# A change to a kernel

A Trainium2 kernel in Tile. Each change is traced through the code before it is run; then its result is given, and at the end why.

## The inputs

From the reference program:

~~~python
D_MODEL = 1024
BATCH = 1
SEQ = 256
DEPTH = 1
ATTN_HEADS = 8
ATTN_HEAD_DIM = 64
ATTN_WIDTH = ATTN_HEADS * ATTN_HEAD_DIM
MOBA_BLOCK = 256
MOBA_TOPK = 3
MOBA_Q_BLOCK = 64
REL_BUCKETS = 32
REL_MAX_DISTANCE = 128
DN_HEADS = 4
DN_HEAD_K = 128
DN_HEAD_V = 128
DN_QK_WIDTH = DN_HEADS * DN_HEAD_K
DN_V_WIDTH = DN_HEADS * DN_HEAD_V
DN_CONV_WIDTH = 4
DN_CONV_CH = 2 * DN_QK_WIDTH + DN_V_WIDTH
DN_CHUNK = 64
D_MIX = ATTN_WIDTH + DN_V_WIDTH
IN_COLS = 4 * ATTN_WIDTH + DN_CONV_CH + DN_V_WIDTH + 2 * DN_HEADS
EPS = 1e-6
kernel_name = "hymba_moba_gated_deltanet_layer"
_drawn_inputs = setup_inputs
def setup_inputs(seed: int = 0) -> dict:
    key = jax.random.key(seed)
    ks = jax.random.split(key, 12)
    f32 = jnp.float32
    x = jax.random.normal(ks[0], (BATCH, SEQ, D_MODEL), f32)
    rel_bias = 0.5 * jax.random.normal(ks[1], (REL_BUCKETS, ATTN_HEADS), f32)
    norm_w = 1.0 + 0.02 * jax.random.normal(ks[2], (DEPTH, D_MODEL), f32)
    w_in = jax.random.normal(ks[3], (DEPTH, D_MODEL, IN_COLS), f32) * D_MODEL ** -0.5
    q_norm_w = 1.0 + 0.02 * jax.random.normal(ks[4], (DEPTH, ATTN_HEAD_DIM), f32)
    k_norm_w = 1.0 + 0.02 * jax.random.normal(ks[5], (DEPTH, ATTN_HEAD_DIM), f32)
    conv_w = jax.random.normal(ks[6], (DEPTH, DN_CONV_WIDTH, DN_CONV_CH), f32) * DN_CONV_WIDTH ** -0.5
    a_log = jnp.log(jax.random.uniform(ks[7], (DEPTH, DN_HEADS), f32, minval=1.0, maxval=16.0))
    dt = jnp.exp(jax.random.uniform(ks[8], (DEPTH, DN_HEADS), f32,
                                    minval=math.log(1e-3), maxval=math.log(1e-1)))
    dt_bias = dt + jnp.log(-jnp.expm1(-dt))
    dn_norm_w = 1.0 + 0.02 * jax.random.normal(ks[9], (DEPTH, DN_HEAD_V), f32)
    w_out = jax.random.normal(ks[10], (DEPTH, D_MIX, D_MODEL), f32) * D_MIX ** -0.5
    return {"x": x, "rel_bias": rel_bias, "norm_w": norm_w, "w_in": w_in,
            "q_norm_w": q_norm_w, "k_norm_w": k_norm_w, "conv_w": conv_w,
            "a_log": a_log, "dt_bias": dt_bias, "dn_norm_w": dn_norm_w, "w_out": w_out}
def setup_inputs(seed=0):
    import zlib
    import numpy as np
    out = dict(_drawn_inputs(seed))
    spreads = {}
    factors = {'norm_w': 4.033, 'q_norm_w': 8.0, 'k_norm_w': 8.0, 'dn_norm_w': 19.623, 'rel_bias': 5.633}
    for name, (base, spread) in spreads.items():
        noise = np.random.default_rng([zlib.crc32(name.encode()), seed]).standard_normal(out[name].shape)
        drawn = base * np.exp(spread * noise) if base else spread * noise
        out[name] = __import__('jax').numpy.asarray(drawn.astype(out[name].dtype))
    for name, factor in factors.items():
        out[name] = (out[name] * factor).astype(out[name].dtype)
    return out
~~~

## The kernel

This version passes the check below. Parts that the changes do not touch are left out, as marked.

~~~python
import math
from contextlib import ExitStack
import concourse.bass as bass
import concourse.tile as tile
from concourse import mybir
from concourse._compat import with_exitstack
F32 = mybir.dt.float32
F32R = mybir.dt.float32r
AF = mybir.ActivationFunctionType
ALU = mybir.AluOpType
AX = mybir.AxisListType
P = 128
S = 256
D = 1024
KT = 8
AH = 8
AD = 64
DH = 4
DK = 128
EPS = 1e-6
NEG = -1e30
ZC = 520
C_ID, C_MN, C_U, C_ND = range(4)
# ... lines 24 to 58 stand in the diff
    rp = ctx.enter_context(tc.tile_pool(name="rp", bufs=2))
    pp = ctx.enter_context(tc.tile_pool(name="pp", bufs=1, space=bass.MemoryType.PSUM))
    dr = ctx.enter_context(tc.tile_pool(name="dr", bufs=1, space=bass.MemoryType.DRAM))
    def new(shape, name, dt=F32):
        return cp.tile(shape, dt, name=name, tag=name)
    def rot(shape, name, tag, bufs=2, dt=F32):
        return rp.tile(shape, dt, name=name, tag=tag, bufs=bufs)
# ... lines 66 to 91 stand in the diff
    def after(a, b):
        tc.add_manual_dep(a.ins, b.ins.name, nosync, reason="activation table order")
# ... lines 94 to 96 left out
    def act(*a, **k):
        i = after(ACT.activation(*a, **k), table[0])
        group.append(i)
        return i
# ... lines 101 to 107 left out
        POOL.tensor_tensor(out=y, in0=m, in1=mhalf.to_broadcast(list(m.shape)), op=ALU.pow)
# ... lines 109 to 111 left out
    POOL.memset(mhalf, -0.5)
    for _ in range(NWARM):
        PE.matmul(psum[7][:, :P], lhsT=ones, rhs=ones, start=True, stop=True)
# ... lines 115 to 120 stand in the diff
    U = cs[:, C_U, :]
# ... lines 122 to 128 stand in the diff
        return [slice(0, n)] if i else [slice(0, S), slice(S, n)]
    def load():
        if len(raws) < len(chunks):
            name, src, n = chunks[len(raws)]
            t = wp.tile([P, WB], F32, name=f"wr_{name}", tag="wr", bufs=4)
# ... lines 134 to 136 left out
    def split():
        if len(halves) < len(chunks):
            name, _, n = chunks[len(halves)]
# ... lines 140 to 147 left out
    def chunk(i):
        while len(raws) < min(i + LD, len(chunks)):
            load()
        while len(halves) < min(i + LS, len(chunks)):
            split()
        return halves[i]
# ... lines 154 to 159 left out
    xh = new([P, KT, S], "xh", F32R)
    xl = new([P, KT, S], "xl", F32R)
    yh = new([P, 8, S], "yh", F32R)
    yl = new([P, 8, S], "yl", F32R)
    rtok = new([P, 2], "rtok")
    rhalf = new([P, 2], "rhalf")
    emt = new([P, 2], "emt")
    rbc = new([P, S], "rbc")
    zd = new([P, 2, 512], "zd")
    bt = new([P, 4, 2], "bt")
# ... lines 170 to 172 left out
    eD = new([P, 8], "eD")
# ... lines 174 to 176 left out
    LT = new([P, 8, P], "LT")
    aT = new([P, 8, P], "aT")
    ktok = new([P, DH, P], "ktok")
    vt = new([P, DH, 2, P], "vt")
    eq = new([P, DH, 2], "eq")
    cv = new([P, DH, 2], "cv")
# ... lines 183 to 193 stand in the diff
    T = new([P, AH, S], "T")
    qkw = new([P, 1], "qkw")
    def gemm(ps, xs, w, k, c, cols, first, last):
        xa, xb = (t[:, k, c * P:(c + 1) * P] for t in xs)
        wh, wl = w
        PE.matmul(ps, lhsT=xa, rhs=wh[:, cols], start=first, stop=False)
        PE.matmul(ps, lhsT=xb, rhs=wh[:, cols], start=False, stop=False)
        PE.matmul(ps, lhsT=xa, rhs=wl[:, cols], start=False, stop=last)
    def two(t):
        return t.rearrange("p (c d) -> p c d", c=2)
# ... lines 204 to 206 left out
        DVE.scalar_tensor_tensor(out=xl[:, k, :], in0=x[:, k, :], scalar=w, in1=xh[:, k, :].bitcast(F32),
                                 op0=ALU.mult, op1=ALU.subtract)
    def norm():
        ps = yield from grab1()
        for i in range(4):
            sq = rot([P, 2, S], f"sq{i}", "k2", 4)
# ... lines 213 to 220 left out
        sq = sqs[0]
        DVE.tensor_tensor(out=sq[:, 0, :], in0=sq[:, 0, :], in1=sq[:, 1, :], op=ALU.add)
        yield W_NORM
        for c in range(2):
            PE.matmul(ps[:, c:c + 1], lhsT=sqs[0][:, 0, c * P:(c + 1) * P], rhs=ones[:, 0:1], start=True, stop=True)
        m = new([P, 2], "mtok")
# ... lines 227 to 234 stand in the diff
                      stop=True)
        ACT.copy(rbc, ps[:, S:])
        free.append(ps)
# ... lines 238 to 240 left out
    def gates(zb):
        while "rtok" not in done:
            yield
        ba = new([P, 2, 8], "ba")
        for c in range(2):
            ACT.activation(ba[:, c, :], zb[2][:, c * S:c * S + 8], AF.Copy, scale=rtok[:, c:c + 1])
        for c in range(2):
            ACT.activation(zd[:, c, 0:248], zb[2][:, c * S + 8:(c + 1) * S], AF.Copy, scale=rtok[:, c:c + 1])
            ACT.activation(zd[:, c, 248:512], zb[c][:, 0:264], AF.Copy, scale=rtok[:, c:c + 1])
# ... lines 250 to 281 stand in the diff
        PE.matmul(gp[:, 0:8], lhsT=U, rhs=g8, start=True, stop=True)
        PE.matmul(gp[:, 8:16], lhsT=ones, rhs=g8, start=True, stop=True)
        DVE.tensor_copy(G, gp[:, 0:8])
        act(eG, G, AF.Exp)
        DVE.tensor_tensor(out=eD, in0=gp[:, 8:16], in1=G, op=ALU.subtract)
        act(eD, eD, AF.Exp)
        DVE.tensor_scalar(out=neG, in0=eG, scalar1=-1.0, scalar2=None, op0=ALU.mult)
# ... lines 289 to 305 left out
    def bias():
# ... lines 307 to 310 left out
        nc.gpsimd.dma_start(rbt[0:32, :], rb)
        yield 8
        b = yield from grab()
        PE.matmul(b[0:8, :384], lhsT=rbt, rhs=oht, start=True, stop=True)
# ... lines 315 to 325 stand in the diff
        a = rot([P, S], f"cv{n}", "cv", CVB)
        src = rot([P, S], f"un{n}", "xr", 2)
        DVE.tensor_tensor(out=src, in0=ps[:, :S], in1=rbc, op=ALU.mult)
        free.append(ps)
# ... lines 330 to 342 left out
    def prep(hp, n, ps):
# ... lines 344 to 347 left out
        heads = (hp, hp + 1)
        hs = slice(hp, hp + 2)
        ss = rot([P, 2, 4], f"ss{hp}", "ss")
        for h in heads:
# ... lines 352 to 356 left out
            for j in range(4):
                jk = rot([P, P], f"js{h}{j}", "jk")
                ACT.activation(jk, t[:, j * P:(j + 1) * P], AF.Square, accum_out=ss[:, h - hp, j:j + 1])
            ACT.copy(ktok[:, h, :], t[:, 0:P])
            free.append(t)
# ... lines 362 to 377 stand in the diff
            kk = yield from grab()
            for c in range(2):
                PE.matmul(kk[:, c * S:(c + 1) * S], lhsT=kq[h][:, 0, c * P:(c + 1) * P],
                          rhs=kq[h][:, 0:2, c * P:(c + 1) * P], start=True, stop=True)
            for c in range(2):
                u = 2 * h + c
                DVE.scalar_tensor_tensor(out=LT[:, u, :], in0=kk[:, c * S:c * S + P], scalar=sj[:, h - hp, c:c + 1],
                                         in1=E[:, u, :], op0=ALU.mult, op1=ALU.mult)
            for c in range(2):
                u = 2 * h + c
                DVE.scalar_tensor_tensor(out=aT[:, u, :], in0=kk[:, c * S + P:(c + 1) * S],
# ... lines 389 to 395 stand in the diff
                PE.transpose(t[:, c * P:(c + 1) * P], vc[h][:, c * P:(c + 1) * P], ident)
            for c in range(2):
# ... lines 398 to 491 stand in the diff
            yield
        b = yield from grab()
        pA, pB, pC, pD = (b[:, i * P:(i + 1) * P] for i in range(4))
        PE.matmul(pA, lhsT=MT[:, u0, :], rhs=vt[:, h, 0, :], start=True, stop=True)
# ... lines 496 to 498 left out
        DVE.tensor_scalar(out=v0, in0=pA, scalar1=cv[:, h, 0:1], scalar2=None, op0=ALU.mult)
        yield W_SC
        PE.matmul(pB, lhsT=ktok[:, h, :], rhs=v0d, start=True, stop=True)
        PE.matmul(pC, lhsT=aT[:, u0, :], rhs=v0, start=True, stop=True)
# ... lines 503 to 513 left out
        PE.matmul(pA, lhsT=kq[h][:, 0, P:], rhs=S0, start=True, stop=True)
        PE.matmul(pD, lhsT=kq[h][:, 1, P:], rhs=S0, start=True, stop=True)
        r1 = rot([P, P], f"r1{h}", "r1")
        DVE.scalar_tensor_tensor(out=r1, in0=pA, scalar=neG[:, u1:u1 + 1], in1=vt[:, h, 1, :],
                                 op0=ALU.mult, op1=ALU.add)
        qs = rot([P, P], f"qs{h}", "qs")
        ACT.mul(qs, pD, eG[:, u1:u1 + 1])
        yield W_SC
        PE.matmul(pB, lhsT=MT[:, u1, :], rhs=r1, start=True, stop=True)
# ... lines 523 to 525 left out
        PE.matmul(pC, lhsT=aT[:, u1, :], rhs=v1, start=True, stop=True)
        DVE.tensor_tensor(out=o[:, 1, :], in0=pC, in1=qs, op=ALU.add)
        sumsq(1)
        DVE.scalar_tensor_tensor(out=so, in0=so, scalar=1.0 / DK, in1=eq[:, h, :], op0=ALU.mult, op1=ALU.add)
# ... lines 530 to 538 left out
        ACT.activation(yh[:, 4 + h, :], b[:, 0:S], AF.Copy, scale=pr[:, P_DNW:P_DNW + 1])
        DVE.scalar_tensor_tensor(out=yl[:, 4 + h, :], in0=b[:, 0:S], scalar=pr[:, P_DNW:P_DNW + 1],
                                 in1=yh[:, 4 + h, :].bitcast(F32), op0=ALU.mult, op1=ALU.subtract)
# ... lines 542 to 633 stand in the diff
        def dn(ps, w, wk, k, first, last):
            PE.matmul(ps, lhsT=w[0][:, wk], rhs=xh[:, k, :], start=first, stop=False)
            PE.matmul(ps, lhsT=w[0][:, wk], rhs=xl[:, k, :], start=False, stop=False)
            PE.matmul(ps, lhsT=w[1][:, wk], rhs=xh[:, k, :], start=False, stop=last)
        zb = []
        for _ in range(3):
# ... lines 640 to 654 left out
        for n in range(12):
            w = chunk(8 + n)
            ps = yield from grab1()
# ... lines 658 to 661 left out
            if n % 6 == 5:
                start(f"prep{n // 3 - 1}", prep(n // 3 - 1, n, ps))
            else:
                early.append((n, ps))
# ... lines 666 to 674 stand in the diff
                    n += 1
# ... lines 676 to 742 stand in the diff
        return free.pop(0)
    DVE.scalar_tensor_tensor(out=qkw, in0=pr[:, P_QW:P_QW + 1], scalar=AD ** -0.5, in1=pr[:, P_KW:P_KW + 1],
                             op0=ALU.mult, op1=ALU.mult)
    for n, _ in enumerate(products()):
# ... lines 747 to 749 left out
def _constants(np):
    i = np.arange(P)
    cst = np.zeros((P, 4, P), np.float32)
# ... lines 753 to 765 left out
    oneh = (np.arange(33)[:, None] == bk[None, :]).astype(np.float32)
    return cst, oneh
def kernel(x, rel_bias, norm_w, w_in, q_norm_w, k_norm_w, conv_w, a_log, dt_bias, dn_norm_w, w_out):
# ... lines 769 to 772 left out
    x, rel_bias, norm_w, w_in, q_norm_w, k_norm_w, conv_w, a_log, dt_bias, dn_norm_w, w_out = (
        np.asarray(a) for a in (x, rel_bias, norm_w, w_in, q_norm_w, k_norm_w, conv_w, a_log, dt_bias, dn_norm_w, w_out))
    w3 = w_in[0].reshape(KT, P, -1)
# ... lines 776 to 783 stand in the diff
    cw = conv_w[0]
    cidx = [(512, 0, 1024)[w] + 128 * h for h in range(DH) for w in range(3)]
    par = f(np.concatenate(
        [norm_w[0].reshape(KT, P).T]
        + [cw[:, o:o + 128].T for o in cidx]
        + [dn_norm_w[0][:, None], np.tile(q_norm_w[0], 2)[:, None], np.tile(k_norm_w[0], 2)[:, None],
           np.tile(a_log[0][None], (P, 1)), np.tile(dt_bias[0][None], (P, 1)),
# ... lines 791 to 803 stand in the diff
~~~

## The check

Each version is built for the chip and then run in the instruction-level simulator with its race detector on. The run must end, and the outputs must be finite and agree with the reference within bounds. A version can fail by a data race, a semaphore race, a deadlock, NaN or inf, wrong values, a read of memory that it has not written, or a refusal by the build. The simulator fills memory that was never written with NaN and refuses most reads of bytes that still belong to an earlier tile. Tile gives a tile its slot at its first write; tiles of one tag take their slots in the order in which the code first writes them, while other ready work may be reordered; a deadlock over slots is found when the kernel is built.

## Change 1, to the kernel above

~~~diff
--- before.py
+++ after.py
@@ -24,35 +24,18 @@
 P_NW, P_CW, P_DNW, P_QW, P_KW, P_AL, P_DT, P_HF = 0, 8, 56, 57, 58, 59, 63, 67
 P_COLS = 68
 CSK, SQA, PY, PN, CVB, PW, W_NORM2, NS, NWARM = 7, (0, 1, 2, 3), (), (), 5, (), 3, 5, 7
-LD, LS, PRI = 7, 4, 100
+TP, SP_ = 1, 0
+LD, LS, PRI, REP = 7, 4, 100, 16
 OUTS = ((0, 2), (0, 0), (1, 2), (1, 0), (0, 3), (1, 3), (0, 1), (1, 1))
-WAITS = {
-    ("attention", 0): 1, ("attention", 1): 1, ("attention", 2): 4, ("attention", 3): 1, ("attention", 4): 6,
-    ("attention", 5): 1, ("attention", 6): 1, ("attention", 7): 1, ("attention", 8): 4, ("base0", 0): 1,
-    ("base0", 1): 47, ("base0", 2): 2, ("base0", 3): 2, ("base0", 4): 6, ("base0", 5): 4, ("base0", 6): 1,
-    ("base0", 7): 2, ("base0", 8): 1, ("base1", 0): 1, ("base1", 1): 29, ("base1", 2): 1, ("base1", 3): 3,
-    ("base1", 4): 1, ("base1", 5): 1, ("base1", 6): 9, ("base1", 7): 2, ("base1", 8): 1, ("bias", 0): 5,
-    ("bias", 1): 1, ("gates", 0): 1, ("gates", 1): 17, ("gates", 2): 2, ("gates", 3): 1, ("head0", 0): 4,
-    ("head0", 1): 2, ("head0", 2): 1, ("head1", 0): 1, ("head1", 1): 3, ("head1", 2): 18, ("head2", 0): 1,
-    ("head2", 1): 3, ("head2", 2): 1, ("head3", 0): 1, ("head3", 1): 4, ("head3", 2): 2, ("head4", 0): 1,
-    ("head4", 1): 14, ("head4", 2): 6, ("head5", 0): 1, ("head5", 1): 24, ("head5", 2): 2, ("head6", 0): 1,
-    ("head6", 1): 24, ("head6", 2): 3, ("head7", 0): 1, ("head7", 1): 23, ("head7", 2): 7, ("heads00", 0): 4,
-    ("heads00", 1): 5, ("heads01", 0): 7, ("heads01", 1): 1, ("heads10", 0): 1, ("heads10", 1): 8,
-    ("heads11", 0): 1, ("heads11", 1): 7, ("norm", 0): 1, ("norm", 1): 4, ("norm", 2): 3, ("prep0", 0): 1,
-    ("prep0", 1): 5, ("prep0", 2): 3, ("prep0", 3): 1, ("prep0", 4): 1, ("prep0", 5): 1, ("prep0", 6): 1,
-    ("prep0", 7): 1, ("prep0", 8): 9, ("prep2", 0): 1, ("prep2", 1): 1, ("prep2", 2): 13, ("prep2", 3): 2,
-    ("prep2", 4): 1, ("prep2", 5): 1, ("prep2", 6): 1, ("prep2", 7): 1, ("prep2", 8): 10, ("scan0", 0): 1,
-    ("scan0", 1): 12, ("scan0", 2): 1, ("scan0", 3): 13, ("scan0", 4): 9, ("scan0", 5): 21, ("scan1", 0): 1,
-    ("scan1", 1): 3, ("scan1", 2): 1, ("scan1", 3): 3, ("scan1", 4): 1, ("scan1", 5): 3, ("scan2", 0): 12,
-    ("scan2", 1): 1, ("scan2", 2): 1, ("scan2", 3): 2, ("scan2", 4): 2, ("scan2", 5): 5, ("scan3", 0): 1,
-    ("scan3", 1): 22, ("scan3", 2): 6, ("scan3", 3): 14, ("scan3", 4): 1, ("scan3", 5): 5,
+AT = {
 }
-SEGS = (2, 0, 1, 3)
-W_NORM, W_BA, W_PREP, W_BASE, W_LV, W_SC, W_Y, W_QK, W_SM, W_PT, W_HD, NH = 7, 16, 4, 34, 2, 3, 5, 6, 2, 2, 3, 4
+SEGS = (0, 1, 2, 3)
+W_NORM, W_BA, W_PREP, W_BASE, W_LV, W_SC, W_Y, W_QK, W_SM, W_PT, W_HD, NP = 7, 16, 4, 34, 2, 3, 5, 6, 2, 2, 3, 2
 @with_exitstack
-def tile_hymba_layer(ctx: ExitStack, tc: tile.TileContext, xt, wz, wdn, wat, wout, rb, cst, oneh, out):
+def tile_hymba_layer(ctx: ExitStack, tc: tile.TileContext, xt, xr, wz, wdn, wqkv, wza, wout, rb, cst, oneh, out):
     nc = tc.nc
     PE, ACT, DVE, POOL = nc.tensor, nc.scalar, nc.vector, nc.gpsimd
+    TINY, SUB = (POOL if t else DVE for t in (TP, SP_))
     ctx.enter_context(tc.manual_schedule(engines={mybir.EngineType.PE}))
     cp = ctx.enter_context(tc.tile_pool(name="cp", bufs=1))
     wp = ctx.enter_context(tc.tile_pool(name="wp", bufs=4))
@@ -66,26 +49,24 @@
     psum = [pp.tile([P, 512], F32, name=f"ps{i}", tag=f"ps{i}") for i in range(8)]
     free = list(psum)
     done = {"scan": 0, "att": 0, "T": 0, "vz": 0}
-    streams = []
+    streams, now = [], [0]
     keep = [2]
     def grab():
         while len(free) <= keep[0]:
             yield
         return free.pop(0)
     def start(name, gen, wait=1):
-        streams.append([gen, WAITS.get((name, 0), wait), name, 0])
+        streams.append([gen, AT.get((name, 0), now[0] + wait), name, 0])
     def advance():
+        now[0] += 1
         for s in list(streams):
-            s[1] -= 1
-            if s[1] <= 0:
+            if s[1] <= now[0]:
                 try:
                     with tc.high_priority(PRI):
                         w = next(s[0])
-                    if w is None:
-                        s[1] = 1
-                    else:
+                    if w is not None:
                         s[3] += 1
-                        s[1] = WAITS.get((s[2], s[3]), w)
+                        s[1] = AT.get((s[2], s[3]), now[0] + w)
                 except StopIteration:
                     streams.remove(s)
     nosync = mybir.DependencyInfo(mybir.DependencyClass.NoSync, mybir.DependencyReason.DATA)
@@ -115,6 +96,7 @@
     px = new([P, P_COLS + KT * S], "px")
     pr = px[:, 0:P_COLS]
     x = px[:, P_COLS:].rearrange("p (k s) -> p k s", k=KT)
+    xres = px[:, P_COLS:].rearrange("p (c d) -> p c d", c=2)
     cs = new([P, 3, P], "cs")
     cs2 = pr[:, P_HF:P_HF + 1]
     ident = cs[:, C_ID, :]
@@ -122,7 +104,8 @@
     WB = 1024
     chunks = ([(f"z{i}", wz[i], ZC) for i in range(KT)]
               + [(f"d{i}", wdn[i], 1024) for i in range(12)]
-              + [(f"a{s}{i}", wat[4 * s + i], 1024) for hf in range(2) for s in SEGS for i in (2 * hf, 2 * hf + 1)]
+              + [(f"a{s}{i}", wqkv[4 * s + i], 1024) if s < 3 else (f"a{s}{i}", wza[i], 1024)
+                 for s in SEGS for i in range(4)]
               + [(f"o{mh}{n}", wout[4 * mh + n], 1024) for mh, n in OUTS])
     raws, halves = [], []
     def parts(i, n):
@@ -183,11 +166,11 @@
     cvd = new([P, DH, 2], "cvd")
     M = new([64, 8, 64], "M")
     MT = new([P, 8, P], "MT")
-    Mts = [new([P, 4, 32], f"Mt{g}") for g in range(2)]
+    Mt = new([P, 320], "Mt")
     for t in (M, MT):
         POOL.memset(t, 0.0)
-    for t in Mts:
-        nc.gpsimd.dma_start(t, cst[:, C_ND, :])
+    for g in range(2):
+        nc.gpsimd.dma_start(Mt[:, 160 * g:160 * g + P], cst[:, C_ND, :])
     qT = new([P, 4, S], "qT")
     kT = new([P, 4, S], "kT")
     V = new([P, 2, 512], "V")
@@ -227,8 +210,8 @@
         DVE.tensor_scalar(out=m, in0=ps[:, 0:2], scalar1=1.0 / D, scalar2=EPS, op0=ALU.mult, op1=ALU.add)
         rsqrt(rtok, m)
         done["rtok"] = 1
-        DVE.tensor_scalar(out=rhalf, in0=rtok, scalar1=0.5, scalar2=None, op0=ALU.mult)
-        DVE.tensor_scalar(out=emt, in0=m, scalar1=EPS, scalar2=None, op0=ALU.mult)
+        POOL.tensor_scalar(out=rhalf, in0=rtok, scalar1=0.5, scalar2=None, op0=ALU.mult)
+        POOL.tensor_scalar(out=emt, in0=m, scalar1=EPS, scalar2=None, op0=ALU.mult)
         yield W_NORM2
         for c in range(2):
             PE.matmul(ps[:, S + c * P:S + (c + 1) * P], lhsT=rtok[:, c:c + 1].to_broadcast([P, P]), rhs=ident, start=True,
@@ -250,32 +233,35 @@
         free.extend(zb)
         beta = new([P, 2, 4], "beta")
         act(beta, ba[:, :, 0:4], AF.Exp, scale=-1.0)
-        DVE.tensor_scalar(out=beta, in0=beta, scalar1=1.0, scalar2=None, op0=ALU.add)
-        DVE.reciprocal(beta, beta)
+        TINY.tensor_scalar(out=beta, in0=beta, scalar1=1.0, scalar2=None, op0=ALU.add)
         eal = new([P, 4], "eal")
         act(eal, pr[:, P_AL:P_AL + 4], AF.Exp)
+        TINY.tensor_scalar(out=eal, in0=eal, scalar1=-1.0, scalar2=None, op0=ALU.mult)
         xa = new([P, 2, 4], "xa")
-        DVE.tensor_tensor(out=xa, in0=ba[:, :, 4:8], in1=pr[:, P_DT:P_DT + 4].unsqueeze(1).to_broadcast([P, 2, 4]),
-                          op=ALU.add)
+        TINY.tensor_tensor(out=xa, in0=ba[:, :, 4:8], in1=pr[:, P_DT:P_DT + 4].unsqueeze(1).to_broadcast([P, 2, 4]),
+                           op=ALU.add)
         ab = new([P, 2, 4], "ab")
-        DVE.scalar_tensor_tensor(out=ab, in0=xa, scalar=-1.0, in1=xa, op0=ALU.mult, op1=ALU.max)
+        TINY.tensor_scalar(out=ab, in0=xa, scalar1=0.0, scalar2=None, op0=ALU.abs_max)
         ea = new([P, 2, 4], "ea")
         act(ea, ab, AF.Exp, scale=-1.0)
         ua = new([P, 2, 4], "ua")
-        DVE.tensor_scalar(out=ua, in0=ea, scalar1=1.0, scalar2=None, op0=ALU.add)
+        TINY.tensor_scalar(out=ua, in0=ea, scalar1=1.0, scalar2=None, op0=ALU.add)
         ln1 = new([P, 2, 4], "ln1")
         act(ln1, ua, AF.Ln)
         rs1 = new([P, 2, 4], "rs1")
-        DVE.scalar_tensor_tensor(out=rs1, in0=ua, scalar=1.0, in1=ea, op0=ALU.subtract, op1=ALU.subtract)
+        TINY.tensor_scalar(out=rs1, in0=ua, scalar1=1.0, scalar2=None, op0=ALU.subtract)
+        TINY.tensor_tensor(out=rs1, in0=rs1, in1=ea, op=ALU.subtract)
         DVE.reciprocal(ua, ua)
-        DVE.tensor_tensor(out=rs1, in0=rs1, in1=ua, op=ALU.mult)
-        DVE.tensor_tensor(out=ln1, in0=ln1, in1=rs1, op=ALU.subtract)
-        DVE.scalar_tensor_tensor(out=ln1, in0=xa, scalar=0.0, in1=ln1, op0=ALU.max, op1=ALU.add)
+        DVE.reciprocal(beta, beta)
+        TINY.tensor_tensor(out=rs1, in0=rs1, in1=ua, op=ALU.mult)
+        TINY.tensor_scalar(out=xa, in0=xa, scalar1=0.0, scalar2=None, op0=ALU.max)
+        TINY.tensor_tensor(out=rs1, in0=xa, in1=rs1, op=ALU.subtract)
+        TINY.tensor_tensor(out=ln1, in0=ln1, in1=rs1, op=ALU.add)
         g = new([P, 4, 2], "g")
-        DVE.scalar_tensor_tensor(out=g.rearrange("p h c -> p c h"), in0=ln1, scalar=-1.0,
-                                 in1=eal.unsqueeze(1).to_broadcast([P, 2, 4]), op0=ALU.mult, op1=ALU.mult)
+        TINY.tensor_tensor(out=g.rearrange("p h c -> p c h"), in0=ln1, in1=eal.unsqueeze(1).to_broadcast([P, 2, 4]),
+                           op=ALU.mult)
         g8 = g.rearrange("p h c -> p (h c)")
-        DVE.tensor_copy(bt.rearrange("p h c -> p c h"), beta)
+        TINY.tensor_copy(bt.rearrange("p h c -> p c h"), beta)
         yield W_BA
         gp = yield from grab()
         gb = yield from grab()
@@ -315,11 +301,11 @@
         brow = rot([8, 384], "brow", "k2", 4)
         ACT.copy(brow, b[0:8, :384])
         free.append(b)
-        bd = dr.tile([32, 8, 384], F32, name="bd")
-        nc.gpsimd.dma_start(bd.rearrange("r h m -> h r m"), brow.unsqueeze(1).to_broadcast([8, 32, 384]))
-        for i in range(4):
-            nc.gpsimd.dma_start(T[32 * i:32 * i + 32], bass.AP(tensor=bd.tensor, offset=bd.offset + 127 - 32 * i,
-                                                               ap=[[8 * 384 - 1, 32], [384, AH], [1, S]]))
+        bd = dr.tile([REP, 8, 384], F32, name="bd")
+        nc.sync.dma_start(bd.rearrange("r h m -> h r m"), brow.unsqueeze(1).to_broadcast([8, REP, 384]))
+        for i in range(P // REP):
+            nc.sync.dma_start(T[REP * i:REP * (i + 1)], bass.AP(tensor=bd.tensor, offset=bd.offset + 127 - REP * i,
+                                                                ap=[[8 * 384 - 1, REP], [384, AH], [1, S]]))
     def conv(n, ps):
         h, w = n // 3, n % 3
         o = P_CW + 4 * n
@@ -362,16 +348,16 @@
             yield 1
         sk = rot([P, 4], f"sk{hp}", "sk")
         sk2 = sk.rearrange("p (h c) -> p h c", c=2)
-        DVE.tensor_scalar(out=sk2, in0=ss[:, :, 0:2], scalar1=EPS, scalar2=None, op0=ALU.add)
-        DVE.tensor_scalar(out=eq[:, hs, :], in0=ss[:, :, 2:4], scalar1=EPS, scalar2=EPS * DK, op0=ALU.add, op1=ALU.mult)
+        TINY.tensor_scalar(out=sk2, in0=ss[:, :, 0:2], scalar1=EPS, scalar2=None, op0=ALU.add)
+        TINY.tensor_scalar(out=eq[:, hs, :], in0=ss[:, :, 2:4], scalar1=EPS, scalar2=EPS * DK, op0=ALU.add, op1=ALU.mult)
         rk = rot([P, 2, 2], f"rk{hp}", "rk")
         rsqrt(rk.rearrange("p h c -> p (h c)"), sk)
-        DVE.tensor_tensor(out=cv[:, hs, :], in0=rk, in1=bt[:, hs, :], op=ALU.mult)
+        TINY.tensor_tensor(out=cv[:, hs, :], in0=rk, in1=bt[:, hs, :], op=ALU.mult)
         sj = rot([P, 2, 2], f"sj{hp}", "sj")
-        DVE.tensor_tensor(out=sj, in0=cv[:, hs, :], in1=rk, op=ALU.mult)
+        TINY.tensor_tensor(out=sj, in0=cv[:, hs, :], in1=rk, op=ALU.mult)
         irk = rot([P, 2, 2], f"irk{hp}", "irk")
-        DVE.tensor_tensor(out=irk, in0=rk, in1=sk2, op=ALU.mult)
-        DVE.tensor_tensor(out=cvd[:, hs, :], in0=sj, in1=eD[:, 2 * hp:2 * hp + 4].rearrange("p (h c) -> p h c", c=2),
+        TINY.tensor_tensor(out=irk, in0=rk, in1=sk2, op=ALU.mult)
+        TINY.tensor_tensor(out=cvd[:, hs, :], in0=sj, in1=eD[:, 2 * hp:2 * hp + 4].rearrange("p (h c) -> p h c", c=2),
                           op=ALU.mult)
         yield 2
         for h in heads:
@@ -389,7 +375,8 @@
                                          scalar=rk[:, h - hp, c:c + 1], in1=E[:, u, :], op0=ALU.mult, op1=ALU.mult)
             free.append(kk)
             yield 1
-        start(f"base{hp // 2}", base(hp // 2))
+        if hp == 2:
+            start("base", base())
         for h in heads:
             t = yield from grab()
             for c in range(2):
@@ -398,94 +385,93 @@
                 ACT.mul(vt[:, h, c, :], t[:, c * P:(c + 1) * P], irk[:, h - hp, c:c + 1])
             free.append(t)
             yield 1
-    def base(gq):
-        us = slice(4 * gq, 4 * gq + 4)
-        pk = rot([P, 16, 4], f"pk{gq}", "pk")
+    def base():
+        pk = rot([P, 16, 8], "pk", "pk", 1)
         for q in range(4):
             r = slice(32 * q, 32 * q + 32)
-            DVE.scalar_tensor_tensor(out=pk[r].rearrange("p i u -> p u i"), in0=LT[r, us, 32 * q + 16:32 * q + 32],
-                                     scalar=cs2[r, 0:1], in1=LT[r, us, 32 * q:32 * q + 16], op0=ALU.mult, op1=ALU.add)
-        Lb = rot([P, 16, 32], f"Lb{gq}", "Lb", 1)
-        DVE.transpose(Lb, pk.unsqueeze(3).to_broadcast([P, 16, 4, 8]))
-        Mt = Mts[gq]
-        tm = rot([P, 4, 16], f"tm{gq}", "tm")
+            DVE.scalar_tensor_tensor(out=pk[r].rearrange("p i u -> p u i"), in0=LT[r, :, 32 * q + 16:32 * q + 32],
+                                     scalar=cs2[r, 0:1], in1=LT[r, :, 32 * q:32 * q + 16], op0=ALU.mult, op1=ALU.add)
+        Lb = rot([P, 16, 64], "Lb", "Lb", 1)
+        DVE.transpose(Lb, pk.unsqueeze(3).to_broadcast([P, 16, 8, 8]))
+        tm = rot([P, 8, 16], "tm", "tm", 1)
         def ap(t, offset, *dims):
             return bass.AP(tensor=t.tensor, offset=t.offset + offset, ap=[list(t.ap[0])] + [list(d) for d in dims])
         for r in range(15):
             w, nc_ = 15 - r, r // 8 + 1
-            t = ap(tm, 0, (32, 2), (16, nc_), (1, w))
-            m = ap(Mt, r + 1, (80, 2), (32, nc_), (1, w))
-            DVE.tensor_tensor(out=t, in0=ap(Lb, 32 * (r + 1) + r, (16, 2), (0, nc_), (32, w)),
-                              in1=ap(Mt, r, (80, 2), (32, nc_), (0, w)), op=ALU.mult)
-            DVE.tensor_tensor(out=m, in0=m, in1=t, op=ALU.subtract)
-        Mp = rot([P, 4, 4, 8], f"Mp{gq}", "Mp")
-        DVE.transpose(Mp.rearrange("p u c g -> p c u g"), Mt)
+            t = ap(tm, 0, (32, 4), (16, nc_), (1, w))
+            m = ap(Mt, r + 1, (80, 4), (32, nc_), (1, w))
+            SUB.tensor_tensor(out=t, in0=ap(Lb, 64 * (r + 1) + r, (16, 4), (0, nc_), (64, w)),
+                              in1=ap(Mt, r, (80, 4), (32, nc_), (0, w)), op=ALU.mult)
+            SUB.tensor_tensor(out=m, in0=m, in1=t, op=ALU.subtract)
+        Mp = rot([P, 8, 4, 8], "Mp", "Mp", 1)
+        for g in range(2):
+            DVE.transpose(Mp[:, 4 * g:4 * g + 4].rearrange("p u c g -> p c u g"),
+                          Mt[:, 160 * g:160 * g + P].rearrange("p (c i) -> p c i", c=4))
         Mp = Mp.rearrange("p u c g -> p u (c g)")
         for q in range(4):
             r = slice(32 * q, 32 * q + 32)
-            DVE.transpose(MT[r, us, r], Mp[r])
+            DVE.transpose(MT[r, :, r], Mp[r])
         yield W_BASE
-        yield from levels(gq, Mp)
-    def levels(gq, Mp):
-        us = slice(4 * gq, 4 * gq + 4)
-        uu = range(4 * gq, 4 * gq + 4)
-        b = yield from grab()
-        b32 = b.rearrange("p (z u i) -> p z u i", z=4, i=32)
+        yield from levels(Mp)
+    def levels(Mp):
+        while len(free) <= keep[0] + 1:
+            yield
+        ba, bb = free.pop(0), free.pop(0)
         qs = q0, q1, q2, q3 = tuple(slice(32 * q, 32 * q + 32) for q in range(4))
-        for i, u in enumerate(uu):
+        a32, b32 = (b.rearrange("p (z u i) -> p z u i", z=2, i=32) for b in (ba, bb))
+        for u in range(8):
             for r in qs:
-                PE.matmul(b32[r, 2, i, 0:16], lhsT=LT[r, u, r], rhs=Mp[r, i, 0:16], start=True, stop=True)
-        X16 = rot([P, 4, 16], f"X16{gq}", "X16")
-        ACT.mul(X16, b32[:, 2, :, 0:16], cs2[:, 0:1])
+                PE.matmul(a32[r, 0, u, 0:16], lhsT=LT[r, u, r], rhs=Mp[r, u, 0:16], start=True, stop=True)
+        X16 = rot([P, 8, 16], "X16", "X16", 1)
+        ACT.mul(X16, a32[:, 0, :, 0:16], cs2[:, 0:1])
         yield W_LV
-        for i, u in enumerate(uu):
+        for u in range(8):
+            for r in qs:
+                PE.matmul(a32[r, 1, u, 0:16], lhsT=MT[r, u, r], rhs=X16[r, u, :], start=True, stop=True)
             for q, r in enumerate(qs):
-                PE.matmul(b32[r, 3, i, 0:16], lhsT=MT[r, u, r], rhs=X16[r, i, :], start=True, stop=True)
-            for q, r in enumerate(qs):
-                PE.matmul(b32[32 * q:32 * q + 16, 3, i, 16:32], lhsT=X16[r, i, :], rhs=MT[r, u, 32 * q + 16:32 * q + 32],
+                PE.matmul(a32[32 * q:32 * q + 16, 1, u, 16:32], lhsT=X16[r, u, :], rhs=MT[r, u, 32 * q + 16:32 * q + 32],
                           start=True, stop=True)
-        DVE.tensor_tensor(out=Mp[:, :, 0:16], in0=Mp[:, :, 0:16], in1=b32[:, 3, :, 0:16], op=ALU.subtract)
+        DVE.tensor_tensor(out=Mp[:, :, 0:16], in0=Mp[:, :, 0:16], in1=a32[:, 1, :, 0:16], op=ALU.subtract)
         for q in range(4):
             r = slice(32 * q, 32 * q + 16)
-            o = MT[r, us, 32 * q + 16:32 * q + 32]
+            o = MT[r, :, 32 * q + 16:32 * q + 32]
             if q % 2:
-                ACT.mul(o, b32[r, 3, :, 16:32], -1.0)
+                ACT.mul(o, a32[r, 1, :, 16:32], -1.0)
             else:
-                DVE.tensor_scalar(out=o, in0=b32[r, 3, :, 16:32], scalar1=-1.0, scalar2=None, op0=ALU.mult)
+                DVE.tensor_scalar(out=o, in0=a32[r, 1, :, 16:32], scalar1=-1.0, scalar2=None, op0=ALU.mult)
         for q in range(2):
-            POOL.tensor_copy(M[qs[q], us, qs[q]], Mp[qs[q]])
+            POOL.tensor_copy(M[qs[q], :, qs[q]], Mp[qs[q]])
         yield W_LV
-        for i, u in enumerate(uu):
+        for u in range(8):
             for r, c in ((q0, q1), (q2, q3)):
-                PE.matmul(b32[c, 0, i, :], lhsT=LT[r, u, c], rhs=Mp[r, i, :], start=True, stop=True)
-        X32 = rot([P, 4, 32], f"X32{gq}", "X32")
+                PE.matmul(b32[c, 0, u, :], lhsT=LT[r, u, c], rhs=Mp[r, u, :], start=True, stop=True)
+        X32 = rot([P, 8, 32], "X32", "X32", 1)
         ACT.copy(X32[q1], b32[q1, 0])
         DVE.tensor_copy(X32[q3], b32[q3, 0])
         yield W_LV
-        for i, u in enumerate(uu):
-            PE.matmul(b32[q1, 1, i, :], lhsT=MT[q1, u, q1], rhs=X32[q1, i, :], start=True, stop=True)
-            PE.matmul(b32[q2, 1, i, :], lhsT=X32[q3, i, :], rhs=MT[q3, u, q3], start=True, stop=True)
-            PE.matmul(b32[q0, 1, i, :], lhsT=X32[q1, i, :], rhs=MT[q1, u, q1], start=True, stop=True)
-        DVE.tensor_scalar(out=M[q1, us, q0], in0=b32[q1, 1], scalar1=-1.0, scalar2=None, op0=ALU.mult)
-        ACT.mul(MT[q2, us, q3], b32[q2, 1], -1.0)
-        ACT.mul(MT[q0, us, q1], b32[q0, 1], -1.0)
+        for u in range(8):
+            PE.matmul(b32[q1, 1, u, :], lhsT=MT[q1, u, q1], rhs=X32[q1, u, :], start=True, stop=True)
+            PE.matmul(b32[q2, 1, u, :], lhsT=X32[q3, u, :], rhs=MT[q3, u, q3], start=True, stop=True)
+            PE.matmul(b32[q0, 1, u, :], lhsT=X32[q1, u, :], rhs=MT[q1, u, q1], start=True, stop=True)
+        DVE.tensor_scalar(out=M[q1, :, q0], in0=b32[q1, 1], scalar1=-1.0, scalar2=None, op0=ALU.mult)
+        ACT.mul(MT[q2, :, q3], b32[q2, 1], -1.0)
+        ACT.mul(MT[q0, :, q1], b32[q0, 1], -1.0)
         yield W_LV
-        b64 = b.rearrange("p (z u i) -> p z u i", z=2, i=64)
-        for i, u in enumerate(uu):
+        a64, b64 = (b.rearrange("p (u i) -> p u i", i=64) for b in (ba, bb))
+        for u in range(8):
             for c in (q2, q3):
-                PE.matmul(b64[c, 1, i, :], lhsT=LT[0:64, u, c], rhs=M[:, u, :], start=True, stop=True)
-        X64 = rot([P, 4, 64], f"X64{gq}", "k2", 4)
-        ACT.copy(X64[64:128], b64[64:128, 1])
+                PE.matmul(a64[c, u, :], lhsT=LT[0:64, u, c], rhs=M[:, u, :], start=True, stop=True)
+        X64 = rot([P, 8, 64], "X64", "k2", 4)
+        ACT.copy(X64[64:128], a64[64:128])
         yield W_LV
-        for i, u in enumerate(uu):
+        for u in range(8):
             for c, o in ((q0, 0), (q1, 32)):
-                PE.matmul(b64[c, 0, i, :], lhsT=X64[64:128, i, o:o + 32], rhs=MT[64:128, u, 64:128], start=True, stop=True)
-        ACT.mul(MT[0:64, us, 64:128], b64[0:64, 0], -1.0)
-        free.append(b)
-        yield W_LV
-        start(f"scan{2 * gq}", scan(2 * gq))
-        yield 1
-        start(f"scan{2 * gq + 1}", scan(2 * gq + 1))
+                PE.matmul(b64[c, u, :], lhsT=X64[64:128, u, o:o + 32], rhs=MT[64:128, u, 64:128], start=True, stop=True)
+        DVE.tensor_scalar(out=MT[0:64, 0:4, 64:128], in0=b64[0:64, 0:4], scalar1=-1.0, scalar2=None, op0=ALU.mult)
+        ACT.mul(MT[0:64, 4:8, 64:128], b64[0:64, 4:8], -1.0)
+        free.extend((ba, bb))
+        for h in range(DH):
+            start(f"scan{h}", scan(h))
     def scan(h):
         u0, u1 = 2 * h, 2 * h + 1
         while h >= 2 and ("scan", h - 2) not in done:
@@ -542,92 +528,92 @@
         free.append(b)
         done["scan"] += 1
         done["scan", h] = 1
-    def heads4(seg, hf, ps):
-        sq = rot([P, 8, AD], f"sqa{seg}{hf}", "qk", 3)
+    def heads(seg, c, ps):
+        sq = rot([P, AH, AD], f"sqa{seg}{c}", "qk", 3)
         ACT.activation(sq.rearrange("p h d -> p (h d)"), ps, AF.Square)
-        s8 = rot([P, 8], f"s8{seg}{hf}", "s8")
+        s8 = rot([P, AH], f"s8{seg}{c}", "s8")
         DVE.tensor_reduce(out=s8, in_=sq, axis=AX.X, op=ALU.add)
-        s82 = s8.rearrange("p (c h) -> p c h", c=2)
-        DVE.scalar_tensor_tensor(out=s82, in0=s82, scalar=1.0 / AD, in1=emt.unsqueeze(2).to_broadcast([P, 2, 4]),
-                                 op0=ALU.mult, op1=ALU.add)
-        r8 = rot([P, 8], f"r8{seg}{hf}", "r8")
+        TINY.tensor_scalar(out=s8, in0=s8, scalar1=1.0 / AD, scalar2=emt[:, c:c + 1], op0=ALU.mult, op1=ALU.add)
+        r8 = rot([P, AH], f"r8{seg}{c}", "r8")
         rsqrt(r8, s8)
-        qn = rot([P, 2, S], f"qn{seg}{hf}", "qk", 3)
-        DVE.tensor_tensor(out=qn.rearrange("p c (h d) -> p (c h) d", h=4), in0=ps.rearrange("p (h d) -> p h d", h=8),
-                          in1=r8.unsqueeze(2).to_broadcast([P, 8, AD]), op=ALU.mult)
+        qn = rot([P, AH, AD], f"qn{seg}{c}", "qk", 3)
+        DVE.tensor_tensor(out=qn, in0=ps.rearrange("p (h d) -> p h d", h=AH),
+                          in1=r8.unsqueeze(2).to_broadcast([P, AH, AD]), op=ALU.mult)
         free.append(ps)
         yield W_QK
         t = yield from grab()
-        for j in range(2):
-            for c in range(2):
-                o = (2 * j + c) * P
-                PE.transpose(t[:, o:o + P], qn[:, c, j * P:(j + 1) * P], ident)
-        js = slice(2 * hf, 2 * hf + 2)
-        tv = t.rearrange("p (j t) -> p j t", j=2)
+        qn = qn.rearrange("p h d -> p (h d)")
+        for j in range(4):
+            PE.transpose(t[:, j * P:(j + 1) * P], qn[:, j * P:(j + 1) * P], ident)
+        tv = t.rearrange("p (j t) -> p j t", j=4)
         if seg == 0:
-            ACT.mul(qT[:, js, :], tv, qkw)
+            ACT.mul(qT[:, :, c * P:(c + 1) * P], tv, qkw)
         else:
-            ACT.copy(kT[:, js, :], tv)
+            ACT.copy(kT[:, :, c * P:(c + 1) * P], tv)
         free.append(t)
         done["T"] += 1
     nm = new([P, AH, 2], "nm")
     sme = new([P, AH, 2], "sme")
     rsm = new([P, AH, 2], "rsm")
-    pair, za = {}, []
-    def head(h):
-        pa, of = h // 2, AD * (h % 2)
-        while h >= NH and ("att", h - NH) not in done:
-            yield
-        b = yield from grab()
-        for c in range(2):
-            PE.matmul(b[:, c * P:c * P + (c + 1) * P], lhsT=qT[of:of + AD, pa, c * P:(c + 1) * P],
-                      rhs=kT[of:of + AD, pa, 0:(c + 1) * P], start=True, stop=True)
-        pb = rot([P, 384], f"pb{h}", "pb", 3)
+    za = []
+    def pair(pa):
+        while pa >= NP and ("att", 2 * (pa - NP)) not in done:
+            yield
+        while len(free) <= keep[0] + 1:
+            yield
+        banks = [free.pop(0), free.pop(0)]
+        two_heads = [(2 * pa + i, banks[i], slice(AD * i, AD * i + AD)) for i in range(2)]
+        for c in range(2):
+            for h, b, r in two_heads:
+                PE.matmul(b[:, c * P:c * P + (c + 1) * P], lhsT=qT[r, pa, c * P:(c + 1) * P], rhs=kT[r, pa, 0:(c + 1) * P],
+                          start=True, stop=True)
+        pbs = [rot([P, 384], f"pb{h}", "pb", 4) for h, _, _ in two_heads]
         for c in range(2):
             w = (c + 1) * P
             r = slice(c * P, c * P + w)
-            DVE.tensor_tensor_reduce(out=pb[:, r], in0=b[:, r], in1=T[:, h, S - w:S], scale=-1.0, scalar=3e38,
-                                     op0=ALU.add, op1=ALU.min, accum_out=nm[:, h, c:c + 1])
-            act(pb[:, r], pb[:, r], AF.Exp, bias=nm[:, h, c:c + 1], scale=-1.0, accum_out=sme[:, h, c:c + 1])
-        DVE.reciprocal(rsm[:, h, :], sme[:, h, :])
-        for c in range(2):
-            r = slice(c * P, (2 * c + 1) * P)
-            if c in PN:
-                ACT.mul(pb[:, r], pb[:, r], rsm[:, h, c:c + 1])
-            else:
-                DVE.tensor_scalar(out=pb[:, r], in0=pb[:, r], scalar1=rsm[:, h, c:c + 1], scalar2=None, op0=ALU.mult)
+            for (h, b, _), pb in zip(two_heads, pbs):
+                DVE.tensor_tensor_reduce(out=pb[:, r], in0=b[:, r], in1=T[:, h, S - w:S], scale=-1.0, scalar=3e38,
+                                         op0=ALU.add, op1=ALU.min, accum_out=nm[:, h, c:c + 1])
+                act(pb[:, r], pb[:, r], AF.Exp, bias=nm[:, h, c:c + 1], scale=-1.0, accum_out=sme[:, h, c:c + 1])
+        hs = slice(2 * pa, 2 * pa + 2)
+        DVE.reciprocal(rsm[:, hs, :], sme[:, hs, :])
+        for (h, b, _), pb in zip(two_heads, pbs):
+            for c in range(2):
+                r = slice(c * P, (2 * c + 1) * P)
+                if c in PN:
+                    ACT.mul(pb[:, r], pb[:, r], rsm[:, h, c:c + 1])
+                else:
+                    DVE.tensor_scalar(out=pb[:, r], in0=pb[:, r], scalar1=rsm[:, h, c:c + 1], scalar2=None, op0=ALU.mult)
         yield W_SM
-        for j in range(3):
-            PE.transpose(b[:, j * P:(j + 1) * P], pb[:, j * P:(j + 1) * P], ident)
-        pT = rot([P, 384], f"pT{h}", "pT", 4)
-        ACT.copy(pT, b[:, 0:384])
-        if pa not in pair:
-            pair[pa] = (h, pT, b)
-            return
-        free.append(b)
+        pTs = []
+        for (h, b, _), pb in zip(two_heads, pbs):
+            for j in range(3):
+                PE.transpose(b[:, j * P:(j + 1) * P], pb[:, j * P:(j + 1) * P], ident)
+            pT = rot([P, 384], f"pT{h}", "pT", 4)
+            ACT.copy(pT, b[:, 0:384])
+            pTs.append(pT)
+        free.append(banks[1])
         yield W_PT
-        while done["vz"] < 2 + 2 * (h // 4):
-            yield
-        other, pT2, b = pair[pa]
-        two_heads = [(g, t, b[AD * (g % 2):AD * (g % 2) + AD, :], slice(g * AD, (g + 1) * AD))
-                     for g, t in ((other, pT2), (h, pT))]
-        for g, t, av, gs in two_heads:
-            PE.matmul(av[:, 0:S], lhsT=V[:, 0, gs], rhs=t[:, 0:S], start=True, stop=False)
-        for g, t, av, gs in two_heads:
-            PE.matmul(av[:, P:S], lhsT=V[:, 1, gs], rhs=t[:, S:], start=False, stop=True)
+        while "V" not in done or ("z", pa // 2) not in done:
+            yield
+        b = banks[0]
+        for (h, _, r), t in zip(two_heads, pTs):
+            PE.matmul(b[r, 0:S], lhsT=V[:, 0, h * AD:(h + 1) * AD], rhs=t[:, 0:S], start=True, stop=False)
+        for (h, _, r), t in zip(two_heads, pTs):
+            PE.matmul(b[r, P:S], lhsT=V[:, 1, h * AD:(h + 1) * AD], rhs=t[:, S:], start=False, stop=True)
         y = rot([P, S], f"ya{pa}", "ya")
         DVE.tensor_tensor(out=y, in0=b[:, 0:S], in1=za[0][:, pa, :], op=ALU.mult)
         free.append(b)
         ACT.copy(yh[:, pa, :], y)
         (POOL if pa in PY else DVE).tensor_tensor(out=yl[:, pa, :], in0=y, in1=yh[:, pa, :].bitcast(F32), op=ALU.subtract)
-        for g in (other, h):
+        for h, _, _ in two_heads:
             done["att"] += 1
-            done["att", g] = 1
+            done["att", h] = 1
     def attention():
-        for h in range(AH):
-            while done["T"] < 2 + 2 * (h // 4):
+        for pa in range(AH // 2):
+            while done["T"] < 4:
                 yield
-            start(f"head{h}", head(h))
+            start(f"pair{pa}", pair(pa))
             yield W_HD
     def products():
         i = 0
@@ -666,9 +652,29 @@
                 convs()
         start("attention", attention())
         n = 20
-        for hf in range(2):
-            cols = slice(hf * S, (hf + 1) * S)
-            for seg in SEGS:
+        for seg in SEGS:
+            if seg < 3:
+                ps = []
+                for _ in range(2):
+                    ps.append((yield from grab1()))
+                for i in range(4):
+                    w = chunk(n)
+                    n += 1
+                    for j in range(2):
+                        for c in range(2):
+                            gemm(ps[c], (xh, xl), w, 2 * i + j, c, slice(j * 512, (j + 1) * 512), i + j == 0, i + j == 4)
+                            yield
+                for c in range(2):
+                    if seg < 2:
+                        start(f"heads{seg}{c}", heads(seg, c, ps[c]))
+                    else:
+                        ACT.mul(V[:, c, :], ps[c], rhalf[:, c:c + 1])
+                        free.append(ps[c])
+                        done["V"] = 1
+                if seg == 1:
+                    nc.sync.dma_start(xres, xr)
+                continue
+            for hf in range(2):
                 ps = yield from grab1()
                 for i in range(2):
                     w = chunk(n)
@@ -676,67 +682,51 @@
                     for j in range(4):
                         k = 4 * i + j
                         for c in range(2):
-                            first, last = k == 0 and c == 0, k == KT - 1 and c == 1
-                            if seg == 3:
-                                dn(ps[:, c * S:(c + 1) * S], w, slice(j * S + c * P, j * S + (c + 1) * P), k, first, last)
-                            else:
-                                gemm(ps[:, c * S:(c + 1) * S], (xh, xl), w, k, c, slice(j * S, (j + 1) * S), first, last)
+                            dn(ps[:, c * S:(c + 1) * S], w, slice(j * S + c * P, j * S + (c + 1) * P), k, k == 0 and c == 0,
+                               k == KT - 1 and c == 1)
                         yield
-                if seg < 2:
-                    start(f"heads{seg}{hf}", heads4(seg, hf, ps))
-                elif seg == 2:
-                    for c in range(2):
-                        ACT.mul(V[:, c, cols], ps[:, c * S:(c + 1) * S], rhalf[:, c:c + 1])
-                    free.append(ps)
-                else:
-                    if not za:
-                        za.append(rot([P, 4, S], "za", "Lb", 1))
-                    zs = rot([P, 2, S], f"zs{hf}", "k2", 4)
-                    DVE.tensor_tensor(out=zs, in0=two(ps), in1=rbc.unsqueeze(1).to_broadcast([P, 2, S]), op=ALU.mult)
-                    free.append(ps)
-                    ez = rot([P, 2, S], f"ez{hf}", "k2", 4)
-                    act(ez, zs, AF.Tanh, scale=0.5)
-                    DVE.scalar_tensor_tensor(out=za[0][:, 2 * hf:2 * hf + 2, :], in0=ez, scalar=1.0, in1=zs, op0=ALU.add,
-                                             op1=ALU.mult)
-                done["vz"] += seg >= 2
+                if not za:
+                    za.append(rot([P, 4, S], "za", "Lb", 1))
+                zs = rot([P, 2, S], f"zs{hf}", "k2", 4)
+                DVE.tensor_tensor(out=zs, in0=two(ps), in1=rbc.unsqueeze(1).to_broadcast([P, 2, S]), op=ALU.mult)
+                free.append(ps)
+                ez = rot([P, 2, S], f"ez{hf}", "k2", 4)
+                act(ez, zs, AF.Tanh, scale=0.5)
+                DVE.scalar_tensor_tensor(out=za[0][:, 2 * hf:2 * hf + 2, :], in0=ez, scalar=1.0, in1=zs, op0=ALU.add,
+                                         op1=ALU.mult)
+                done["z", hf] = 1
         po, ot = {}, {}
-        def acc(mh, m):
-            if mh == 1 and m == 3:
-                return po[1][2][:, 0:S]
-            return po[mh][m // 2][:, (m % 2) * S:(m % 2 + 1) * S]
-        def oproj(mh, n, m, w, first, last):
-            ps = acc(mh, m)
-            alone = mh == 1 and m > 1
-            for j in range(2):
-                k = 2 * (2, 3, 0, 1)[n] + j
-                o = slice(j * 512 + m * P, j * 512 + (m + 1) * P)
-                PE.matmul(ps, lhsT=w[0][:, o], rhs=yh[:, k, :], start=(first and j == 0 and (m % 2 == 0 or alone)), stop=False)
-                PE.matmul(ps, lhsT=w[0][:, o], rhs=yl[:, k, :], start=False, stop=False)
-                PE.matmul(ps, lhsT=w[1][:, o], rhs=yh[:, k, :], start=False, stop=(last and j == 1 and (m % 2 == 1 or alone)))
+        def oproj(ps, n, c, j, w, first, last):
+            k = 2 * (2, 3, 0, 1)[n] + j
+            r = slice(c * P, (c + 1) * P)
+            o = slice(j * 512, (j + 1) * 512)
+            PE.matmul(ps, lhsT=yh[:, k, r], rhs=w[0][:, o], start=first and j == 0, stop=False)
+            PE.matmul(ps, lhsT=yl[:, k, r], rhs=w[0][:, o], start=False, stop=False)
+            PE.matmul(ps, lhsT=yh[:, k, r], rhs=w[1][:, o], start=False, stop=last and j == 1)
+        def result(mh, c, h, cols):
+            r = slice(512 * mh + cols.start, 512 * mh + cols.stop)
+            DVE.tensor_tensor(out=ot[mh][:, c, cols], in0=po[mh][c][:, cols], in1=xres[:, c, r], op=ALU.add)
+            (nc.sync, nc.scalar)[h].dma_start(out[:, c, r], ot[mh][:, c, cols])
         keep[0] = 0
         for i, (mh, n) in enumerate(OUTS):
             first = mh not in po
             last = (mh, n) == [t for t in OUTS if t[0] == mh][-1]
             if first:
                 po[mh] = []
-                for _ in range(2 + mh):
+                for _ in range(2):
                     po[mh].append((yield from grab1()))
+                ot[mh] = wp.tile([P, 2, 512], F32, name=f"ot{mh}", tag="wr", bufs=4)
             while not all(d in done for d in ((("scan", 0), ("scan", 1)), (("scan", 2), ("scan", 3)), [("att", h) for h in range(4)],
                                               [("att", h) for h in range(4, AH)])[n]):
                 yield
             w = chunk(36 + i)
-            for m in range(4):
-                oproj(mh, n, m, w, first, last)
-                yield
+            for c in range(2):
+                for j in range(2):
+                    oproj(po[mh][c], n, c, j, w, first, last)
+                    yield
                 if last:
-                    cc = (m,) if mh == 1 and m > 1 else (m - 1, m) if m % 2 else ()
-                    for c in cc:
-                        if mh not in ot:
-                            ot[mh] = wp.tile([P, 4, S], F32, name=f"ot{mh}", tag="wr", bufs=4)
-                        DVE.tensor_tensor(out=ot[mh][:, c, :], in0=acc(mh, c), in1=x[:, 4 * mh + c, :], op=ALU.add)
-                    if cc:
-                        (nc.sync, nc.scalar)[m % 2].dma_start(out[:, 4 * mh + cc[0]:4 * mh + m + 1, :],
-                                                              ot[mh][:, cc[0]:m + 1, :])
+                    for h in range(2):
+                        result(mh, c, h, slice(h * S, (h + 1) * S))
     def grab1():
         while not free:
             yield
@@ -776,8 +766,10 @@
     idx = [(2560, 2048, 3072)[w] + 128 * h for h in range(DH) for w in range(3)]
     wz = f(np.concatenate([w3[:, :, 4096:4104], w3[:, :, 3584:4096]], axis=2))
     wdn = f(np.stack([w3[:, :, o:o + 128].transpose(1, 0, 2).reshape(P, 1024) for o in idx]))
-    wat = f(np.stack([w3[4 * i:4 * i + 4, :, 256 * s:256 * s + 256].transpose(1, 0, 2).reshape(P, 1024)
-                      for s in range(8) for i in range(2)]))
+    wqkv = f(np.stack([w3[2 * i:2 * i + 2, :, 512 * s:512 * s + 512].transpose(1, 0, 2).reshape(P, 1024)
+                       for s in range(3) for i in range(4)]))
+    wza = f(np.stack([w3[4 * i:4 * i + 4, :, 1536 + 256 * s:1792 + 256 * s].transpose(1, 0, 2).reshape(P, 1024)
+                      for s in range(2) for i in range(2)]))
     wo3 = w_out[0].reshape(4, 2, P, D)
     wo = f(np.stack([wo3[n, :, :, 512 * m:512 * m + 512].transpose(1, 0, 2).reshape(P, 1024)
                      for m in range(2) for n in (2, 3, 0, 1)]))
@@ -791,13 +783,14 @@
            (np.arange(P)[:, None] % 32 >= 16).astype(np.float32)], axis=1))
     xt = f(np.concatenate([par, x[0].T.reshape(KT, P, S).transpose(1, 0, 2).reshape(P, KT * S)], axis=1))
     cst, oneh = _constants(np)
-    arrays = {"xt": xt, "wz": wz, "wdn": wdn, "wat": wat, "wout": wo, "rb": f(rel_bias),
+    xr = f(x[0].reshape(2, P, D).transpose(1, 0, 2))
+    arrays = {"xt": xt, "xr": xr, "wz": wz, "wdn": wdn, "wqkv": wqkv, "wza": wza, "wout": wo, "rb": f(rel_bias),
               "cst": cst, "oneh": oneh}
     nc = _bacc.Bacc("TRN2", target_bir_lowering=False, num_devices=1)
     aps = {k: nc.dram_tensor(k, a.shape, mybir.dt.from_np(a.dtype), kind="ExternalInput").ap() for k, a in arrays.items()}
-    out = nc.dram_tensor("out_t", [P, KT, S], F32, kind="ExternalOutput").ap()
+    out = nc.dram_tensor("out_t", [P, 2, D], F32, kind="ExternalOutput").ap()
     with tile.TileContext(nc, schedule_with_timeline_sim=True) as tc:
         tile_hymba_layer(tc, out=out, **aps)
     r = run_bass_kernel_spmd(nc, [arrays], core_ids=[0])
     o = r.results[0]["out_t"]
-    return f(o.transpose(1, 0, 2).reshape(D, S).T)[None]
+    return f(o.transpose(1, 0, 2).reshape(S, D))[None]
~~~

### Trace

1. Hunks in order.
 - Constants: `WAITS` goes, `AT` is empty, `TP, SP_ = 1, 0`, `REP` 16, `SEGS` 0..3, `NP` 2. TINY is Pool, SUB is DVE.
 - `start`/`advance` use absolute steps.
 - `xres` aliases the x part of `px`. Chunks come from `wqkv`, `wza`. One `Mt` [P,320] replaces two tiles. `rhalf`, `emt` move to Pool.
 - Gates chain is rewritten on Pool. Bias uses 16 copies and the sync queue. Small prep operations move to Pool.
 - `base`/`levels` cover 8 units at once with two banks. All scans start together.
 - `heads` works per token half, `pair` on two banks. Products give q, k, v whole banks. Output is token-major. The host repacks.

2. Scheduler. Previously s[1] counted down. Now `now[0] + w` is compared with `now[0]`. When w is None, s[1] stays at or below now, so the stream retries at the next advance. Equivalent, with default waits.

3. `Mt` gaps. The DMAs fill columns 0..127 and 160..287; 128..159 and 288..319 stay unwritten. Is a gap read? `ap(Mt, r + 1, (80, 4), (32, nc_), (1, w))`: blocks start at 0, 80, 160, 240.
 - r=0: w=15, nc_=1, last column 240+1+14=255.
 - r=8: nc_=2, w=7, last 240+32+9+6=287.
 - r=14: w=1, 240+32+15=287.
 - Block 80 ends at 127. The transposes read exactly 160g..160g+127. No gap is touched.

4. `Lb`. `pk` broadcasts to 16×64; each i gives two 32-blocks, u 0..3 and u 4..7. After the block transpose, L[i,j] of group g sits at 64i+32g+j. The loop reads 64(r+1)+r with steps (16,4), so j = r, 16+r of group 0, then of group 1. That pairs with Mt blocks 0, 80, 160, 240. The last address for r=14 is 960+14+48=1022, below 1024. `tm` reaches 96+16+6 at r=8, below 128. `Mp[:, 4*g:4*g+4]` receives group g, the same inner order as before.

5. `levels` banks. z=2, u=8, i=32 makes 512 columns.
 - a32 z=0 feeds X16; z=1 receives the diagonal products; every matmul is start/stop, so cleared bits harm nothing already complete.
 - b32 z=0 then z=1: q1 of `bb` is written from row tile q0, then from row tile q1. Could they collide? The second needs `X32[q1]`, which ACT copies from the first.
 - a64 overwrites all of `ba` in q2, q3 after `Mp` and `MT` read it; b64 overwrites `bb` q0, q1 after its readers. These are tracked tile accesses.
 - Final DVE and ACT reads of `bb` share a bank; by the Trainium skill's PSUM page that would collide if simultaneous, but they are two engines in one tensor, which the dependency tracker serialises.
 - `M` lower blocks: q0q0 and q1q1 from Pool, q1q0 from DVE, upper from the memset. Complete before `rhs=M[:, u, :]`.

6. Does base start with all of LT? It starts after prep 2's loop over kk. prep 0 is earlier in `streams`, passes the same gate no later, and each kk bank is freed within its step. So LT of heads 0, 1 is issued first. `vt` for heads 2, 3 follows the start; base then takes 34 plus several 2-step waits, against two grabs by prep. A starved grab would reverse this, but `kk` and `t` banks return at once.

7. Bank starvation. `levels` and `pair` want four free while `keep` is 2. In seg 2 products hold 2, pairs 0 and 1 hold one each when waiting for V: 4 remain, enough. Pairs beyond 1 wait on `("att", 2 * (pa - NP))`. In the output phase `keep` is 0; `po` takes 2, later 4, leaving 4 for pairs and scans. No closed circle.

8. Tags. `Lb` has one slot: Lb is traced long before `za`, since 48 product yields lie between the last conv and seg 3. `qk` with 3: the fourth tile reuses sqa00, already reduced. `pb` and `pT` with 4 hold two pairs; the third pair waits for att. `k2` tiles are all [P,512] or smaller. `ot` takes `wr` slots on first write at i=6, after loads and splits up to chunk 43 are traced. Space: pb adds 1536 bytes and Mt 256; the total cannot be formed.

9. Gates arithmetic. eal is negated once; |xa| by `abs_max`; rs1 = ((ua−1)−ea)/ua; then max(xa,0) − rs1, plus ln1: the old softplus. g = ln1·(−exp a_log). beta is exp, +1, reciprocal. Are the Pool operands legal? All are SBUF: `ba`, `pr`, `ss`, `rk`, `eD`, `m`. None is PSUM. Whether Pool takes `abs_max` the Trainium skill does not say; `pow` already runs there.

10. Bias. Partition p=16i+r reads row r, index 127−16i−r+s = 127−p+s, from 0 to 382 of 384. `bd` has rows 0..15. Right.

11. Products. first: i+j==0 only at (0,0); last: i+j==4 only at (3,1). k=2i+j agrees with `w3[2*i:2*i+2]` at column j*512. Chunk count: 12+4=16, indices 20..35; outputs from 36. `wza[2*s+i]` starts at 1536+256s, k=4i+j. V scaling per token half uses `rhalf[:, c:c+1]`, and both halves are issued before any yield after `done["V"]`.

12. `heads`: 8 heads of token half c; scalar2 `emt[:, c:c+1]` fits. Transposed pair j goes to `qT[:, j, c*P...]`. Four increments of T match `done["T"] < 4`. In `pair`, pT columns 0:256 are keys of block 0, 256:384 block 1 for late queries; the start flags touch separate quadrant halves.

13. `xres`: the DMA overwrites x after seg 1. All reads of x lie in norm and the xh/xl split, traced before this DMA, so the overwrite gets its wait. `pr` columns are apart.

14. Output. Row order `(2,3,0,1)[n]` matches `wo`; start at j=0 of n=2, stop at j=1 of n=1, for each bank. `result` adds token c, columns 512mh+cols; the host reshapes (c,p) to tokens. Consistent with `xr`.

15. Weighing. No printed line fails. The riskiest new access is the merged Mt/Lb elimination, closed by `(80, 4)` against `160 * g`. Residual risks are Pool operand rules, unseen activation-table ordering and slot order under the new timing. A pass is forecast.

Verdict before the run: it passes the check (chance of passing: 80 in 100).

### Result

The version was refused by the build.

~~~text
AssertionError: tensor_scalar on nc.gpsimd: op0=abs_max and op1=bypass must each be one of bypass, add, subtract, mult, max, min, is_equal, is_gt, is_ge, is_le, is_lt, the Pool engine's TENSOR_SCALAR op set (neuron-cc: NCC_IXCG966 "Instruction engine check failed (Pool)"; a bit-vector op pair is a Vector-engine-only form there, NCC_IBIR766). not_equal and the bit-vector ops run on nc.vector.tensor_scalar; divide, pow, mod and abs_max on neither engine's tensor_scalar
  line 793, in kernel: tile_hymba_layer(tc, out=out, **aps)
  line 737, in tile_hymba_layer: advance()
  line 66, in advance: w = next(s[0])
  line 244, in gates: TINY.tensor_scalar(out=ab, in0=xa, scalar1=0.0, scalar2=None, op0=ALU.abs_max)
~~~

## Trying a fix

The build refuses `op0=ALU.abs_max` in `TINY.tensor_scalar(out=ab, in0=xa, ...)` at line 244, in `gates`. The change sets `TP` to 1, so `TINY` is the Pool engine, and the message keeps `abs_max` out of both engines' `tensor_scalar`. The earlier line formed the absolute value as max(-xa, xa) in one `DVE.scalar_tensor_tensor`; its replacement is the fault. Step 9 raised the question and left it open. A repair has to give |xa| with listed operations: min(xa, 0) times -2, plus xa. Both factors are exact, so the value is the same to the bit. Switching `TP` would move the whole chain off Pool. The other printed `TINY.tensor_scalar` calls use only add, subtract, mult and max, so none shares the slip.

~~~diff
--- before.py
+++ after.py
@@ -242,5 +242,6 @@
                            op=ALU.add)
         ab = new([P, 2, 4], "ab")
-        TINY.tensor_scalar(out=ab, in0=xa, scalar1=0.0, scalar2=None, op0=ALU.abs_max)
+        TINY.tensor_scalar(out=ab, in0=xa, scalar1=0.0, scalar2=-2.0, op0=ALU.min, op1=ALU.mult)
+        TINY.tensor_tensor(out=ab, in0=ab, in1=xa, op=ALU.add)
         ea = new([P, 2, 4], "ea")
         act(ea, ab, AF.Exp, scale=-1.0)
~~~

`min` and `mult` both stand in the message's list, and the change already uses a Pool `tensor_tensor` with add. For negative xa the sum is -2xa + xa, exactly -xa; otherwise it is xa. The in-place add touches the same partitions on the same cores, and no new tile appears. The build stopped in `gates`, so the merged elimination, the bank waits, the slot order and the space total remain untested; they carry most of the risk. Chance of passing: 73 in 100.

The patched version passed the check.

The run confirms that `min`, `mult` and the Pool add build, and that the rest of change 1 passes with them; it tested no hunk alone, and the patched version was not run on a chip. The patch cures the fault for the check and adds no order beyond the data's own. It keeps the chain on Pool at the price of one more instruction for |xa|. No other printed place needs mending.

## Why change 1 failed

What decides the case is an op set that belongs to one instruction on one engine: an op counts as legal only for the exact instruction and engine that carry it. The rule comes from the build's message. Before the change the absolute value was a `DVE.scalar_tensor_tensor` of `ALU.mult` and `ALU.max`, so this form of `tensor_scalar` was never asked of the builder.

On a chip. The build refuses this version, so no program exists and nothing reaches a chip.

The trace in hindsight. Step 9 went wrong. It asked "Are the Pool operands legal?", answered only for memory ("All are SBUF"), and on the op itself leaned on "`pow` already runs there". The `pow` that runs there is `POOL.tensor_tensor(out=y, in0=m, in1=mhalf.to_broadcast(list(m.shape)), op=ALU.pow)`, a different instruction, so it says nothing about `tensor_scalar`. The message bars `pow` from `tensor_scalar` too.

The diff itself gave the warning: the removed line built |xa| from mult and max, and the new one is the only printed `tensor_scalar` with an op outside add, subtract, mult and max. Step 15 stated "No printed line fails", which is false, since the refused line is printed in the diff. It mentioned "Pool operand rules" as residual risk yet called the merged Mt/Lb elimination the riskiest access; the patched version passed with that elimination as written.

Step 8 gave `Mt` 256 bytes more. Two tiles of 128 fp32 are 1024 bytes and one of 320 is 1280, so that stands. The other base tiles change size without changing the reserved space: `pk`, `tm`, `Mp`, `X16` and `X32` double in size while their slots go from two to one, the `Lb` slot was already 4096 bytes because `za` shares its tag, and `X64` is no larger than the `k2` slot. The run of the patched version showed no second fault.

To carry over. When a change moves small arithmetic to another engine or rewrites it as `tensor_scalar`, check each op against the set allowed for that exact instruction on that engine; an op accepted by `tensor_tensor` is no evidence, and `abs_max` is refused in `tensor_scalar` on both Pool and Vector.
